# A change to a kernel

A Trainium2 kernel in Tile. Each change is traced through the code before it is run; then its result is given, and at the end why.

## The inputs

From the reference program:

~~~python
D_MODEL = 1024
BATCH = 1
SEQ = 1024
DEPTH = 2
DEC_BATCH = 8
DEC_SEQ = 1
PAST_LEN = 8192
PAGE_SIZE = 128
N_HYB_LAYERS = (DEPTH + 1) // 2
N_SSM_LAYERS = DEPTH // 2
CONV_WIDTH = 4
CHUNK = 64
NORM_EPS = 1e-6
GDN_HEADS = 4
GDN_KEY_DIM = 128
GDN_VAL_DIM = 128
GDN_QKV_DIM = GDN_HEADS * (2 * GDN_KEY_DIM + GDN_VAL_DIM)
GDN_OUT_DIM = GDN_HEADS * GDN_VAL_DIM
RET_HEADS = 4
RET_KEY_DIM = 64
RET_VAL_DIM = 128
RET_OUT_DIM = RET_HEADS * RET_VAL_DIM
ROPE_BASE = 10000.0
HYB_MIX_DIM = GDN_OUT_DIM + RET_OUT_DIM
HYB_IN_SIZES = (GDN_QKV_DIM, GDN_OUT_DIM, GDN_HEADS, GDN_HEADS,
                RET_HEADS * RET_KEY_DIM, RET_HEADS * RET_KEY_DIM, RET_OUT_DIM, RET_OUT_DIM)
HYB_IN_DIM = sum(HYB_IN_SIZES)
SSM_INNER = 2 * D_MODEL
SSM_HEAD_DIM = 64
SSM_HEADS = SSM_INNER // SSM_HEAD_DIM
SSM_GROUPS = 4
SSM_HEADS_PER_GROUP = SSM_HEADS // SSM_GROUPS
SSM_STATE = 128
SSM_CONV_DIM = SSM_INNER + 2 * SSM_GROUPS * SSM_STATE
SSM_IN_DIM = sum(SSM_IN_SIZES)
~~~

The reference program's inputs, by name, type and shape:

~~~text
x_prompt: float32 [1, 1024, 1024]
x_sample: float32 [8, 1, 1024]
state_gdn: float32 [1, 8, 4, 128, 128]
state_gdn_conv: float32 [1, 8, 3, 1536]
state_ret: float32 [1, 8, 4, 64, 128]
state_ssm: float32 [1, 8, 32, 128, 64]
state_ssm_conv: float32 [1, 8, 3, 3072]
norm_mix: float32 [2, 1024]
norm_mlp: float32 [2, 1024]
norm_final: float32 [1024]
w_in_hyb: float32 [1, 1024, 3592]
gdn_conv_w: float32 [1, 4, 1536]
gdn_a_log: float32 [1, 4]
gdn_dt_bias: float32 [1, 4]
gdn_norm_w: float32 [1, 128]
ret_norm_w: float32 [1, 512]
w_out_hyb: float32 [1, 1024, 1024]
w_in_ssm: float32 [1, 1024, 5152]
ssm_conv_w: float32 [1, 4, 3072]
ssm_conv_b: float32 [1, 3072]
ssm_dt_bias: float32 [1, 32]
ssm_a_log: float32 [1, 32]
ssm_d: float32 [1, 32]
ssm_norm_w: float32 [1, 2048]
w_out_ssm: float32 [1, 2048, 1024]
mlp_w1: float32 [2, 1024, 4096]
mlp_w2: float32 [2, 4096, 1024]
~~~

## The kernel

This version passes the check below. Parts that the changes do not touch are left out, as marked.

~~~python
import math
from contextlib import ExitStack
import numpy as np
import concourse.bass as bass
import concourse.tile as tile
from concourse import mybir
F32 = mybir.dt.float32
F32R = mybir.dt.float32r
BF16 = mybir.dt.bfloat16
AF = mybir.ActivationFunctionType
ALU = mybir.AluOpType
AX = mybir.AxisListType
PSUM = bass.MemoryType.PSUM
P = 128
T = 1032
SEQ = 1024
NDEC = 8
NW = 344
# ... lines 19 to 43 left out
HF = 15
# ... lines 45 to 47 left out
for _n, _w in (("perm", 128), ("rdt", 512), ("qdec", 256), ("kdec", 4), ("gend", 2), ("gcol", 2), ("gam", 4),
               ("hmask", 2), ("bmask", 16)):
# ... lines 50 to 52 left out
class Kern:
    def __init__(self, ctx, tc, I, O):
        self.ctx, self.tc, self.nc, self.I, self.O = ctx, tc, tc.nc, I, O
        nc = self.nc
        self.cp = ctx.enter_context(tc.tile_pool(name="cp", bufs=1))
        self.wp = ctx.enter_context(tc.tile_pool(name="wp", bufs=1))
        self.xp = ctx.enter_context(tc.tile_pool(name="xp", bufs=1))
        self.pp = ctx.enter_context(tc.tile_pool(name="pp", bufs=1, space=PSUM))
        c0 = self.cp.tile([P, 516], F32, name="c0")
        nc.sync.dma_start(c0, I["c0"])
        self.ident = c0[:, 0:128]
# ... lines 64 to 68 left out
        nc.sync.dma_start(self.vec, I["vec"])
# ... lines 70 to 75 left out
    def pg(self, n=NW):
        return self.pp.tile([P, 512], F32, tag="g", name="pg", bufs=3)
    def pm(self):
        return self.pp.tile([P, 512], F32, tag="m", name="pm", bufs=3)
    def load_w(self, src, n, normw=None, lo_eng=None):
        nc = self.nc
        raw = self.wp.tile([P, 512], F32, tag="raw", name="raw", bufs=3)
        nc.sync.dma_start(raw[:, :n], src)
        if normw is not None:
            r3 = raw[:, :n].rearrange("p (k c) -> p k c", k=4)
            nc.gpsimd.tensor_tensor(out=r3, in0=r3, in1=normw.unsqueeze(2).to_broadcast([P, 4, n // 4]), op=ALU.mult)
        hi = self.wp.tile([P, 512], F32R, tag="hl", name="whi", bufs=6)
        lo = self.wp.tile([P, 512], F32R, tag="hl", name="wlo", bufs=6)
# ... lines 89 to 96 left out
    def gemm_tile(self, src, M, normw, evict):
        pss = [self.pg() for n in range(3)]
        for kh in range(2):
            hi, lo = self.load_w(src[:, kh * 4 * M:(kh + 1) * 4 * M], 4 * M, None if normw is None else normw[:, kh * 4:kh * 4 + 4])
            for n in range(3):
                for k4 in range(4):
                    k = kh * 4 + k4
                    s = slice(k4 * M, (k4 + 1) * M)
                    self.mm3(pss[n][:M, :NW], hi[:, s], lo[:, s], self.xh[k][:, NSL[n]], self.xl[k][:, NSL[n]],
                             k == 0, k == KT - 1)
        for n in range(3):
            evict(n, pss[n][:M, :NW])
    def gemm_flush(self, src, ah, al, evict):
        for m in range(8):
            hi, lo = self.load_w(src[m], 512, None, self.nc.gpsimd)
            for n in range(3):
                ps = self.pg()
# ... lines 114 to 132 left out
    def rsqrt(self, out, src, tp, name):
# ... lines 134 to 136 left out
        while len(v.shape) < len(sh):
            v = v.unsqueeze(2)
# ... lines 139 to 160 left out
    def load_x(self):
        nc, tc = self.nc, self.tc
        with tc.tile_pool(name="lx", bufs=1) as tp:
            ssq = tp.tile([P, T], F32, name="ssq0")
            for m in range(KT):
                xr = tp.tile([P, T], F32, tag="xr", name="xr", bufs=4)
                nc.sync.dma_start(xr, self.I["xT"][:, m, :])
# ... lines 168 to 170 left out
    def softplus(self, out, x, tp, tag, bufs=None):
# ... lines 172 to 209 left out
    def layer(self, l):
        tc = self.tc
        nk = 16 if l else 8
        with ExitStack() as es:
# ... lines 214 to 217 left out
            with tc.tile_pool(name=f"mix{l}", bufs=1, reuse_waits="tile") as gp:
# ... lines 219 to 228 left out
        raw = tp.tile([P, T], F32, tag="mraw", name="mraw", bufs=2)
# ... lines 230 to 236 left out
    def hyb_mixers(self, gp):
        nc, tc, I, O = self.nc, self.tc, self.I, self.O
        st = self.gdn_setup(gp)
        self.ret_setup(gp, st)
        wi = iter(range(28))
        def proj(dst, off=0):
            normw = self.V("mix0", 0, 8)
            def ev(n, ps):
                nc.vector.tensor_tensor(out=dst[:, off + n * NW:off + (n + 1) * NW], in0=ps, in1=self.rstd_bc[:, NSL[n]], op=ALU.mult)
            self.gemm_tile(I["wih"][next(wi)], 128, normw, ev)
        def gate(k):
            z = gp.tile([P, T], F32, tag="z", name="z", bufs=3)
            proj(z)
            self.silu2(z, 0.5, gp)
            nc.gpsimd.tensor_scalar(out=st["dz"][:, k, :], in0=z[:, SEQ:T], scalar1=1.0, scalar2=None, op0=ALU.mult)
            return z
        def head(h):
            feat = {}
            for i, kind in enumerate("qkv"):
                ti = i * 4 + h
                xc = gp.tile([P, 3 + T], F32, tag="xc", name="xc", bufs=2)
                nc.gpsimd.memset(xc[:, 0:3], 0.0)
                proj(xc, 3)
                nc.gpsimd.tensor_scalar(out=st["gco"][:, ti, :], in0=xc[:, 3 + 1021:3 + 1032], scalar1=1.0, scalar2=None, op0=ALU.mult)
                f = gp.tile([P, T], F32, tag="f", name="f" + kind, bufs=4)
                self.conv_silu(f, xc, st["gst"][:, ti], lambda i, ti=ti: st["cwh"][:, ti * 4 + i:ti * 4 + i + 1], None, gp)
                nc.gpsimd.tensor_scalar(out=st["dqkv"][:, i, h, :], in0=f[:, SEQ:T], scalar1=1.0, scalar2=None, op0=ALU.mult)
                feat[kind] = f
            feat["z"] = gate(h)
            self.gdn_head(gp, h, feat, st)
            nc.gpsimd.dma_start(self.spill[h], feat["z"][:, 0:SEQ])
        def ret(t):
            rr = []
            for i in range(2):
                f = gp.tile([P, T], F32, tag="f", name="rf", bufs=4)
                normw = self.V("mix0", 0, 8)
                raw = gp.tile([P, 3 + T], F32, tag="xc", name="xr", bufs=2)
                proj(raw)
# ... lines 275 to 281 stand in the diff
                    nc.gpsimd.tensor_tensor(out=f[:, NSL[n]], in0=raw[:, NSL[n]], in1=cs[:, 0, :], op=ALU.mult)
                    nc.vector.tensor_tensor(out=f[:, NSL[n]], in0=f[:, NSL[n]], in1=b, op=ALU.add)
                nc.gpsimd.tensor_scalar(out=st["drqk"][:, i, t, :], in0=f[:, SEQ:T], scalar1=1.0, scalar2=None, op0=ALU.mult)
                rr.append(f)
            vv = []
            for j in range(2):
                f = gp.tile([P, T], F32, tag="f", name="rv", bufs=4)
                proj(f)
# ... lines 290 to 295 stand in the diff
        head(0)
        head(1)
# ... lines 298 to 308 stand in the diff
        nc.sync.dma_start(c1f, I["c1"])
        c1 = gp.tile([P, 7 * 128], BF16, name="c1")
        nc.vector.tensor_copy(c1, c1f)
        mask = {b: c1[:, i * 128:(i + 1) * 128] for i, b in enumerate([1] + MASK_STEPS)}
        gst = gp.tile([P, 12, 3, NDEC], F32, name="gst")
        nc.sync.dma_start(gst, I["gconv"])
        gco = gp.tile([P, 12, 11], F32, name="gco")
        cwh = gp.tile([P, 48], F32, name="cwh")
        nc.vector.tensor_scalar(out=cwh, in0=self.V("gcw", 0, 48), scalar1=0.5, scalar2=None, op0=ALU.mult)
        gnh = gp.tile([P, 5], F32, name="gnh")
        nc.vector.tensor_scalar(out=gnh, in0=self.V("gnw", 0, 5), scalar1=0.5, scalar2=None, op0=ALU.mult)
        dqkv = gp.tile([P, 3, 4, NDEC], F32, name="dqkv")
        dz = gp.tile([P, 8, NDEC], F32, name="dz")
        normw = self.V("mix0", 0, 8)
        ba = gp.tile([8, T], F32, tag="row", name="ba")
        self.gemm_tile(I["wba"], 8, normw, lambda n, ps: nc.vector.tensor_tensor(
            out=ba[:, NSL[n]], in0=ps, in1=self.rstd_bc[:8, NSL[n]], op=ALU.mult))
        bt = gp.tile([P, 9, 8], F32, name="bt")
        nc.gpsimd.memset(bt, 0.0)
        pt = self.pm()
        for c in range(9):
            w = 128 if c < 8 else 8
            nc.tensor.transpose(pt[:w, c * 8:c * 8 + 8], ba[:, c * 128:c * 128 + w], self.ident[:8, :8])
        nc.scalar.copy(bt[:, 0:8, :], pt[:, 0:64].rearrange("p (c k) -> p c k", c=8))
        nc.scalar.copy(bt[:8, 8, :], pt[:8, 64:72])
        beta = gp.tile([P, 9, 4], F32, name="beta")
        nc.scalar.activation(beta, bt[:, :, 0:4], AF.Tanh, scale=0.5)
        nc.vector.tensor_scalar(out=beta, in0=beta, scalar1=0.5, scalar2=0.5, op0=ALU.mult, op1=ALU.add)
        ga = gp.tile([P, 9, 4], F32, name="ga")
        nc.vector.tensor_tensor(out=ga, in0=bt[:, :, 4:8], in1=self.V("gdtb", 0, 4).unsqueeze(1).to_broadcast([P, 9, 4]), op=ALU.add)
# ... lines 339 to 342 left out
        nc.vector.scalar_tensor_tensor(out=g, in0=g, scalar=-1.0, in1=ea.unsqueeze(1).to_broadcast([P, 9, 4]), op0=ALU.mult, op1=ALU.mult)
# ... lines 344 to 374 left out
    def ps2(self):
        return self.pp.tile([P, 512], F32, tag="s", name="ps", bufs=2)
    def gdn_head(self, gp, h, feat, st):
        nc = self.nc
        v, a, g, t = nc.vector, nc.scalar, nc.gpsimd, nc.tensor
        ident = self.ident
        def half(name):
            return gp.tile([P, 4, 128], F32, tag="hf", name=name, bufs=HF)
        def pair(name):
            return gp.tile([P, 2, 128], F32, tag="xw", name=name, bufs=6)
        def bc(x, n=4):
            return x.unsqueeze(2).to_broadcast([P, n, 128])
        def b3(x, n=4):
            return x.unsqueeze(1).to_broadcast([P, n, 128])
        def v3(x):
            return x.rearrange("p (c k) -> p c k", k=128)
        B = []
        for bi in range(2):
# ... lines 393 to 395 left out
            for kind in "kqv":
# ... lines 397 to 399 left out
                if kind == "v":
                    V = half("V")
# ... lines 402 to 405 left out
                ss = gp.tile([P, 4], F32, tag="ss" + kind, name="ss" + kind, bufs=2)
                v.tensor_reduce(out=ss, in_=sq, axis=AX.X, op=ALU.add)
                v.tensor_scalar(out=ss, in0=ss, scalar1=EPS, scalar2=None, op0=ALU.add)
                rr = gp.tile([P, 4], F32, tag="rr" + kind, name="rr" + kind, bufs=2)
                self.rsqrt(rr, ss, gp, "rr")
# ... lines 411 to 416 left out
            for kind in "kq":
# ... lines 418 to 433 left out
            pk = self.pm()
            for j in range(4):
                t.matmul(pk[:, j * 128:(j + 1) * 128], lhsT=fT["k"][:, j, :], rhs=fT["k"][:, j, :], start=True, stop=True)
            for j in range(4):
                v.scalar_tensor_tensor(out=LT[:, j, :], in0=pk[:, j * 128:(j + 1) * 128], scalar=st["beta"][:, c0 + j, h:h + 1],
                                       in1=DT[:, j, :], op0=ALU.mult, op1=ALU.mult)
            pk = self.pm()
            for j in range(4):
                t.matmul(pk[:, j * 128:(j + 1) * 128], lhsT=fT["k"][:, j, :], rhs=fT["q"][:, j, :], start=True, stop=True)
            v.tensor_tensor(out=QD, in0=v3(pk), in1=DT, op=ALU.mult)
# ... lines 444 to 446 left out
            B.append(dict(V=V, Kd=Kd, kT=fT["k"], qT=fT["q"], LT=LT, QD=QD, XT=XT))
        units = [(B[bi], slice(2 * i, 2 * i + 2)) for bi in range(2) for i in range(2)]
        for b in MASK_STEPS:
            Xs, Ws = [], []
            for u, s in units:
# ... lines 452 to 456 left out
                Xs.append(X)
            for (u, s), X in zip(units, Xs):
# ... lines 459 to 463 left out
                Ws.append(W)
# ... lines 465 to 469 left out
        S = None
        for bi in range(2):
            u = B[bi]
# ... lines 473 to 475 left out
            for j in range(4):
# ... lines 477 to 480 left out
                if S is not None:
                    t.matmul(p1[:, 0:128], lhsT=u["kT"][:, j, :], rhs=S, start=True, stop=True)
                    t.matmul(p1[:, 128:256], lhsT=u["qT"][:, j, :], rhs=S, start=True, stop=True)
# ... lines 484 to 496 left out
                Sn = gp.tile([P, 128], F32, tag="S", name="S", bufs=3)
                if S is not None:
                    v.scalar_tensor_tensor(out=Sn, in0=S, scalar=col("egend"), in1=p3[:, 0:128], op0=ALU.mult, op1=ALU.add)
# ... lines 500 to 503 left out
                S = Sn
            sq = gp.tile([P, 4, 128], F32, tag="Y", name="sqy", bufs=3)
            a.activation(sq, Y, AF.Square)
            ss = gp.tile([P, 4], F32, tag="ssy", name="ssy", bufs=2)
            v.tensor_reduce(out=ss, in_=sq, axis=AX.X, op=ALU.add)
            v.tensor_scalar(out=ss, in0=ss, scalar1=1.0 / 128, scalar2=EPS, op0=ALU.mult, op1=ALU.add)
            rr = gp.tile([P, 4], F32, tag="rry", name="rry", bufs=2)
            self.rsqrt(rr, ss, gp, "rry")
# ... lines 512 to 517 left out
        nc.sync.dma_start(self.O["pgdn"][h], S)
    def gdn_decode(self, gp, st):
        nc = self.nc
        v, a, g, t = nc.vector, nc.scalar, nc.gpsimd, nc.tensor
        ident = self.ident
        dq, dz = st["dqkv"], st["dz"]
        def small(name, sh):
            return gp.tile(sh, F32, name=name)
        sq = small("dsq", [P, 2, 32])
        a.activation(sq, dq[:, 0:2].rearrange("p i h b -> p i (h b)"), AF.Square)
        ps = self.pm()
        t.matmul(ps[:64, 0:56], lhsT=sq.rearrange("p i k -> p (i k)"), rhs=self.ones[:, :56], start=True, stop=True)
        rs = small("drs", [64, 1])
        v.tensor_scalar(out=rs, in0=ps[:64, 0:1], scalar1=EPS, scalar2=None, op0=ALU.add)
        self.rsqrt(rs, rs, gp, "drs")
        v.tensor_scalar(out=rs[0:32], in0=rs[0:32], scalar1=128.0 ** -0.5, scalar2=None, op0=ALU.mult)
        ps = self.pm()
        t.matmul(ps[:, 0:64], lhsT=rs[:, 0:1].to_broadcast([64, P]), rhs=ident[:64, :64], start=True, stop=True)
        kq = small("dkq", [P, 32, 2])
        for i in range(2):
            v.tensor_tensor(out=kq[:, :, 1 - i], in0=ps[:, i * 32:i * 32 + 32], in1=dq[:, i].rearrange("p h b -> p (h b)"), op=ALU.mult)
        bg = small("dbg2", [8, 2, 4, 8])
        for i, src in enumerate((st["beta"], st["g"])):
            v.tensor_tensor(out=bg[:, i], in0=src[:8, 8, :].unsqueeze(2).to_broadcast([8, 4, 8]),
                            in1=ident[:8, :8].unsqueeze(1).to_broadcast([8, 4, 8]), op=ALU.mult)
        ps = self.pm()
        t.matmul(ps[:, 0:64], lhsT=self.ones[:8, :], rhs=bg.rearrange("p i h b -> p (i h b)"), start=True, stop=True)
        be = small("dbe", [P, 32])
        v.tensor_copy(be, ps[:, 0:32])
        eg = small("deg", [P, 32])
        a.activation(eg, ps[:, 32:64], AF.Exp)
        pr = small("dpr", [P, 32])
        v.tensor_tensor(out=pr, in0=kq[:, :, 0], in1=kq[:, :, 1], op=ALU.mult)
        pqk = self.pm()
        t.matmul(pqk[:, 0:32], lhsT=self.ones, rhs=pr, start=True, stop=True)
        S, pks = [], self.ps2()
        for h in range(4):
            s = gp.tile([P, 8, 128], F32, tag="f", name="dS", bufs=4)
            nc.sync.dma_start(s, self.I["gstate"][h])
            S.append(s)
            for b in range(8):
                i = h * 8 + b
                t.matmul(pks[:, 2 * i:2 * i + 2], lhsT=s[:, b, :], rhs=kq[:, i, :], start=True, stop=True)
        pk3 = pks[:, 0:64].rearrange("p (i k) -> p i k", k=2)
        d = small("dd", [P, 32])
        v.tensor_tensor(out=d, in0=pk3[:, :, 0], in1=eg, op=ALU.mult)
        v.tensor_tensor(out=d, in0=dq[:, 2].rearrange("p h b -> p (h b)"), in1=d, op=ALU.subtract)
        v.tensor_tensor(out=d, in0=d, in1=be, op=ALU.mult)
        y = small("dy", [P, 32])
        v.tensor_tensor(out=y, in0=pk3[:, :, 1], in1=eg, op=ALU.mult)
        y2 = small("dy2", [P, 32])
        v.tensor_tensor(out=y2, in0=pqk[:, 0:32], in1=d, op=ALU.mult)
        v.tensor_tensor(out=y, in0=y, in1=y2, op=ALU.add)
        pt = self.pm()
        t.transpose(pt[:32, 0:128], d, ident)
        t.transpose(pt[:32, 128:256], kq[:, :, 0], ident)
        dkT = small("dkT", [32, 256])
        a.copy(dkT, pt[:32, 0:256])
        for h in range(4):
            dm = gp.tile([32, 8, 128], F32, tag="z", name="dm", bufs=3)
            v.tensor_tensor(out=dm, in0=dkT[:, 0:128].unsqueeze(1).to_broadcast([32, 8, 128]),
                            in1=ident[:32, h * 8:h * 8 + 8].unsqueeze(2).to_broadcast([32, 8, 128]), op=ALU.mult)
            g.tensor_tensor(out=S[h], in0=S[h], in1=eg[:, h * 8:h * 8 + 8].unsqueeze(2).to_broadcast([P, 8, 128]), op=ALU.mult)
            for i in range(2):
                po = self.pm()
                t.matmul(po, lhsT=dkT[:, 128:256], rhs=dm[:, i * 4:i * 4 + 4, :].rearrange("p b v -> p (b v)"), start=True, stop=True)
                v.tensor_tensor(out=S[h][:, i * 4:i * 4 + 4, :], in0=S[h][:, i * 4:i * 4 + 4, :],
                                in1=po.rearrange("p (b v) -> p b v", b=4), op=ALU.add)
            nc.gpsimd.dma_start(self.O["sgdn"][h], S[h])
        self.decode_norm(gp, y, st["gnh"], [0] * 4, dz, 0, False)
    def decode_norm(self, gp, y, wh, wcols, dz, k0, centre):
        nc = self.nc
        v, a, t = nc.vector, nc.scalar, nc.tensor
        n = f"dn{k0}"
        if centre:
            pm = self.pm()
            t.matmul(pm[:, 0:32], lhsT=self.ones, rhs=y, start=True, stop=True)
            mean = gp.tile([P, 32], F32, name=n + "m")
            v.tensor_scalar(out=mean, in0=pm[:, 0:32], scalar1=1.0 / 128, scalar2=None, op0=ALU.mult)
            v.tensor_tensor(out=y, in0=y, in1=mean, op=ALU.subtract)
        sq = gp.tile([P, 32], F32, name=n + "s")
        a.activation(sq, y, AF.Square)
        ps = self.pm()
        t.matmul(ps[:32, 0:56], lhsT=sq, rhs=self.ones[:, :56], start=True, stop=True)
        rs = gp.tile([32, 1], F32, name=n + "r")
        v.tensor_scalar(out=rs, in0=ps[:32, 0:1], scalar1=1.0 / 128, scalar2=EPS, op0=ALU.mult, op1=ALU.add)
        self.rsqrt(rs, rs, gp, "dn")
        ps = self.pm()
        t.matmul(ps[:, 0:32], lhsT=rs[:, 0:1].to_broadcast([32, P]), rhs=self.ident[:32, :32], start=True, stop=True)
        v.tensor_tensor(out=y, in0=y, in1=ps[:, 0:32], op=ALU.mult)
        for h in range(4):
            v.scalar_tensor_tensor(out=self.dmix[:, k0 + h, :], in0=y[:, h * 8:h * 8 + 8], scalar=wh[:, wcols[h]:wcols[h] + 1],
                                   in1=dz[:, k0 + h, :], op0=ALU.mult, op1=ALU.mult)
    def ret_setup(self, gp, st):
        nc = self.nc
        c2 = gp.tile([P, RC_N], F32, name="c2")
        nc.sync.dma_start(c2, self.I["c2"])
        for n, (o, w) in RC.items():
            st[n] = c2[:, o:o + w]
        st["drqk"] = gp.tile([P, 2, 2, NDEC], F32, name="drqk")
        st["drv"] = gp.tile([P, 4, NDEC], F32, name="drv")
    def ret_pair(self, gp, t2, qf, kf, vf, gg, st):
        nc = self.nc
        v, a, g, t = nc.vector, nc.scalar, nc.gpsimd, nc.tensor
        ident = self.ident
        def half(name):
            return gp.tile([P, 4, 128], F32, tag="hf", name=name, bufs=HF)
        def v3(x):
            return x.rearrange("p (c k) -> p c k", k=128)
        S = None
        for bi in range(2):
# ... lines 629 to 634 left out
            v.tensor_tensor(out=kd.rearrange("p c (h k) -> p c h k", h=2), in0=pt.rearrange("p (c h k) -> p c h k", c=4, h=2),
                            in1=st["kdec"][:, 2 * t2:2 * t2 + 2].unsqueeze(1).unsqueeze(3).to_broadcast([P, 4, 2, 64]), op=ALU.mult)
            V = []
            for j2 in range(2):
# ... lines 639 to 641 left out
                V.append(half("rV"))
                a.copy(V[j2], v3(pt))
            qd = half("rqd")
            g.tensor_tensor(out=qd, in0=qf[:, cols].rearrange("p (c k) -> p c k", c=4),
                            in1=st["qdec"][:, t2 * 128:t2 * 128 + 128].unsqueeze(1).to_broadcast([P, 4, 128]), op=ALU.mult)
            M = []
            for j2 in range(2):
# ... lines 649 to 653 left out
                k = 2 * t2 + j2
                M.append(half("rM"))
                v.tensor_tensor(out=M[j2], in0=v3(p1), in1=st["rdt"][:, k * 128:k * 128 + 128].unsqueeze(1).to_broadcast([P, 4, 128]), op=ALU.mult)
            p2 = [self.ps2() for j2 in range(2)]
            for j in range(4):
                for j2 in range(2):
                    r = slice(64 * j2, 64 * j2 + 64)
                    o = p2[j2][:, j * 128:j * 128 + 128]
                    t.matmul(o, lhsT=M[j2][:, j, :], rhs=V[j2][:, j, :], start=True, stop=S is None)
                    if S is not None:
                        t.matmul(o, lhsT=qd[r, j, :], rhs=S[r, :], start=False, stop=True)
# ... lines 665 to 668 left out
                Sn = gp.tile([P, 128], F32, tag="S", name="rS", bufs=3)
                if S is None:
                    v.tensor_copy(Sn, p3[:, 0:128])
                else:
                    v.scalar_tensor_tensor(out=Sn, in0=S, scalar=st["gend"][:, t2:t2 + 1], in1=p3[:, 0:128], op0=ALU.mult, op1=ALU.add)
                S = Sn
            for j2 in range(2):
                k = 2 * t2 + j2
# ... lines 677 to 681 left out
                v.tensor_tensor(out=y, in0=yp, in1=mean.unsqueeze(2).to_broadcast([P, 4, 128]), op=ALU.subtract)
                sq = half("rsq")
                a.activation(sq, y, AF.Square)
                ss = gp.tile([P, 4], F32, tag="ssy", name="rss", bufs=2)
                v.tensor_reduce(out=ss, in_=sq, axis=AX.X, op=ALU.add)
                v.tensor_scalar(out=ss, in0=ss, scalar1=1.0 / 128, scalar2=EPS, op0=ALU.mult, op1=ALU.add)
                rr = gp.tile([P, 4], F32, tag="rry", name="rry", bufs=2)
                self.rsqrt(rr, ss, gp, "rry")
                g.tensor_tensor(out=y, in0=y, in1=rr.unsqueeze(2).to_broadcast([P, 4, 128]), op=ALU.mult)
                pt = self.ps2()
                for j in range(4):
                    t.transpose(pt[:, j * 128:(j + 1) * 128], y[:, j, :], ident)
                z = gg[j2][:, cols]
                v.scalar_tensor_tensor(out=z, in0=pt, scalar=st["gnh"][:, 1 + k:2 + k], in1=z, op0=ALU.mult, op1=ALU.mult)
        nc.sync.dma_start(self.O["pret"][t2], S)
    def ret_decode(self, gp, st):
        nc = self.nc
        v, a, g, t = nc.vector, nc.scalar, nc.gpsimd, nc.tensor
        ident = self.ident
        def small(name, sh):
            return gp.tile(sh, F32, name=name)
        qm, km = small("rqm", [P, 2, 2, 8]), small("rkm", [P, 2, 2, 8])
        for i, dst in enumerate((qm, km)):
            v.tensor_tensor(out=dst, in0=st["drqk"][:, i].unsqueeze(2).to_broadcast([P, 2, 2, 8]),
                            in1=st["hmask"].unsqueeze(1).unsqueeze(3).to_broadcast([P, 2, 2, 8]), op=ALU.mult)
        v.tensor_scalar(out=km, in0=km, scalar1=0.125, scalar2=None, op0=ALU.mult)
        pr = small("rpr", [P, 32])
        v.tensor_tensor(out=pr, in0=qm.rearrange("p t h b -> p (t h b)"), in1=km.rearrange("p t h b -> p (t h b)"), op=ALU.mult)
        pqk = self.pm()
        t.matmul(pqk[:, 0:32], lhsT=self.ones, rhs=pr, start=True, stop=True)
        pk = self.ps2()
        S = []
        for t2 in range(2):
            s = gp.tile([P, 8, 128], F32, tag="f", name="drS", bufs=4)
            nc.sync.dma_start(s, self.I["rstate"][t2])
            S.append(s)
            for b in range(8):
                o = t2 * 16 + b * 2
                t.matmul(pk[:, o:o + 2], lhsT=s[:, b, :], rhs=qm[:, t2, :, b], start=True, stop=True)
        y = small("rdy", [P, 4, 8])
        y2 = small("rdy2", [P, 32])
        drv = st["drv"].rearrange("p h b -> p (h b)")
        v.tensor_tensor(out=y2, in0=pqk[:, 0:32], in1=drv, op=ALU.mult)
        yf = y.rearrange("p h b -> p (h b)")
        v.tensor_tensor(out=y.rearrange("p (t h) b -> p t h b", t=2), in0=pk[:, 0:32].rearrange("p (t b h) -> p t h b", t=2, b=8, h=2),
                        in1=st["gam"].rearrange("p (t h) -> p t h", t=2).unsqueeze(3).to_broadcast([P, 2, 2, 8]), op=ALU.mult)
        v.tensor_tensor(out=yf, in0=yf, in1=y2, op=ALU.add)
        pt = self.pm()
        t.transpose(pt[:32, 0:128], drv, ident)
        t.transpose(pt[:32, 128:256], km.rearrange("p t h b -> p (t h b)"), ident)
        vk = small("rvk", [32, 256])
        a.copy(vk, pt[:32, 0:256])
        for t2 in range(2):
            dm = gp.tile([32, 8, 128], F32, tag="z", name="rdm", bufs=3)
            v.tensor_tensor(out=dm, in0=vk[:, 0:128].unsqueeze(1).to_broadcast([32, 8, 128]),
                            in1=st["bmask"][:32, t2 * 8:t2 * 8 + 8].unsqueeze(2).to_broadcast([32, 8, 128]), op=ALU.mult)
            for i in range(2):
                po = self.pm()
                t.matmul(po, lhsT=vk[:, 128:256], rhs=dm[:, i * 4:i * 4 + 4, :].rearrange("p b v -> p (b v)"), start=True, stop=True)
                ss = S[t2][:, i * 4:i * 4 + 4, :].rearrange("p b v -> p (b v)")
                v.scalar_tensor_tensor(out=ss, in0=ss, scalar=st["gcol"][:, t2:t2 + 1], in1=po, op0=ALU.mult, op1=ALU.add)
            nc.gpsimd.dma_start(self.O["sret"][t2], S[t2])
        self.decode_norm(gp, yf, st["gnh"], [1, 2, 3, 4], st["dz"], 4, True)
    def mlp(self, l, acc, last):
        nc, tc, I = self.nc, self.tc, self.I
        normw = self.V("mlp%d" % l, 0, 8)
        with tc.tile_pool(name=f"mlp{l}", bufs=1, reuse_waits="tile") as tp:
            ssq = tp.tile([P, T], F32, name="ssqm")
            parts = {}
            def up(t):
                hi = tp.tile([P, T], F32R, tag="a2", name="ahi", bufs=14)
                lo = tp.tile([P, T], F32R, tag="a2", name="alo", bufs=14)
                parts[t] = (hi, lo)
                def ev(n, ps):
                    s = NSL[n]
                    r = tp.tile([P, NW], F32, tag="r", name="r", bufs=4)
                    nc.vector.scalar_tensor_tensor(out=r, in0=ps, scalar=0.0, in1=self.rstd_bc[:, s], op0=ALU.max, op1=ALU.mult)
                    nc.scalar.activation(hi[:, s], r, AF.Square)
                    nc.gpsimd.tensor_tensor(out=r, in0=r, in1=r, op=ALU.mult)
                    nc.vector.tensor_tensor(out=lo[:, s], in0=r, in1=hi[:, s].bitcast(F32), op=ALU.subtract)
                self.gemm_tile(I["w1"][l, t], 128, normw, ev)
            def down(b):
                ks = range(4 * b, 4 * b + 4)
                def ev(m, n, ps):
                    s = acc[m][:, NSL[n]]
                    nc.vector.tensor_tensor(out=s, in0=s, in1=ps, op=ALU.add)
                    if b == HID // 4 - 1:
                        if last:
                            self.square_piece(m, n, s, ssq, tp)
                        else:
                            self.split_piece(m, n, s, ssq, tp)
                self.gemm_flush(I["w2"][l, b], [parts[k][0] for k in ks], [parts[k][1] for k in ks], ev)
# ... lines 774 to 781 left out
            if last:
                for m in range(KT):
                    y = tp.tile([P, T], F32, tag="a2", name="yo", bufs=14)
                    nc.vector.scalar_tensor_tensor(out=y, in0=acc[m], scalar=self.V("fin", m), in1=self.rstd_bc, op0=ALU.mult, op1=ALU.mult)
                    nc.sync.dma_start(self.O["yT"][:, m, :], y)
    def out_proj(self, name, nblk, order):
        nc, tc = self.nc, self.tc
        with tc.tile_pool(name="op" + name, bufs=1, reuse_waits="tile") as tp:
            ssq = tp.tile([P, T], F32, name="ssq" + name)
            for blk in range(nblk):
                parts = [self.load_mixed(k, tp, self.dmix[:, k, :]) for k in order[blk * 4:blk * 4 + 4]]
                def ev(m, n, ps, blk=blk):
# ... lines 794 to 802 left out
                self.gemm_flush(self.I[name][blk], [p[0] for p in parts], [p[1] for p in parts], ev)
            self.rstd_from(ssq, tp)
    def ssm_setup(self, gp):
        nc, I = self.nc, self.I
        st = {}
        gst = gp.tile([P, 24, 3, NDEC], F32, name="sst")
        nc.sync.dma_start(gst, I["sconv"])
# ... lines 810 to 815 left out
        nc.sync.dma_start(c3, I["c3"])
# ... lines 817 to 819 left out
        raw = gp.tile([32, T], F32, tag="row", name="dtraw", bufs=1)
        self.gemm_tile(I["wdt"], 32, self.V("mix1", 0, 8), lambda n, ps: nc.vector.tensor_tensor(
            out=raw[:, NSL[n]], in0=ps, in1=self.rstd_bc[:32, NSL[n]], op=ALU.mult))
        sh = [P, 9, 32]
        x = gp.tile(sh, F32, tag="hf", name="sx", bufs=SHF)
# ... lines 825 to 831 left out
        nc.vector.tensor_tensor(out=x, in0=x, in1=self.V("sdtb", 0, 32).unsqueeze(1).to_broadcast(sh), op=ALU.add)
        dt = gp.tile(sh, F32, name="dt")
        self.softplus(dt, x, gp, "hf", SHF)
        ea = gp.tile([P, 32], F32, name="sea")
        nc.scalar.activation(ea, self.V("salog", 0, 32), AF.Exp)
        g = gp.tile(sh, F32, tag="hf", name="sg", bufs=SHF)
        nc.vector.scalar_tensor_tensor(out=g, in0=dt, scalar=-1.0, in1=ea.unsqueeze(1).to_broadcast(sh), op0=ALU.mult, op1=ALU.mult)
# ... lines 839 to 849 left out
        nc.scalar.activation(egend.rearrange("p c h -> p (c h)"), pc[:, 256:512], AF.Exp)
        ghl = gp.tile([P, 8, 64], F32, tag="hf", name="sghl", bufs=SHF)
        ghr = gp.tile([P, 8, 32], F32R, tag="hf", name="sghr", bufs=SHF)
        nc.scalar.copy(ghr, gc)
        nc.scalar.copy(ghl[:, :, 0:32], ghr.bitcast(F32))
        nc.vector.tensor_tensor(out=ghl[:, :, 32:64], in0=gc, in1=ghr.bitcast(F32), op=ALU.subtract)
        grow = gp.tile([64, SEQ], F32R, tag="row", name="sgrow", bufs=1)
        for half in range(2):
            pt = self.pm()
            for j in range(4):
                nc.tensor.transpose(pt[:64, j * 128:(j + 1) * 128], ghl[:, half * 4 + j, :], self.ident)
            nc.scalar.copy(grow[:, half * 512:half * 512 + 512], pt[:64, :])
        sel = gp.tile([64, 32], F32R, name="ssel")
        nc.vector.tensor_tensor(out=sel, in0=self.ident[:64, 0:32], in1=self.ident[:64, 32:64], op=ALU.add)
        gd = gp.tile([8, 8, 32], F32, tag="hf", name="gd", bufs=SHF)
        nc.vector.tensor_tensor(out=gd, in0=g[:8, 8, :].unsqueeze(1).to_broadcast([8, 8, 32]),
                                in1=self.ident[:8, :8].unsqueeze(2).to_broadcast([8, 8, 32]), op=ALU.mult)
        pd = self.pm()
        nc.tensor.matmul(pd[:, 0:256], lhsT=self.ones[:8, :], rhs=gd.rearrange("p b h -> p (b h)"), start=True, stop=True)
        egb = gp.tile([P, 8, 32], F32, name="egb")
        nc.scalar.activation(egb.rearrange("p b h -> p (b h)"), pd[:, 0:256], AF.Exp)
        pt = self.pm()
        nc.tensor.transpose(pt[:32, 0:8], dt[:8, 8, :], self.ident[:8, :8])
        nc.tensor.transpose(pt[:32, 8:16], g[:8, 8, :], self.ident[:8, :8])
        dg = gp.tile([32, 16], F32, name="dgd")
        nc.scalar.copy(dg, pt[:32, 0:16])
        st.update(dt=dt, gc=gc, kdf=kdf, egend=egend, grow=grow, sel=sel, egb=egb, dg=dg)
        return st
# ... lines 878 to 895 stand in the diff
            B = gp.tile([P, T], F32, tag="bc", name="B", bufs=3)
# ... lines 897 to 913 stand in the diff
        nc = self.nc
        v, a, t = nc.vector, nc.scalar, nc.tensor
        ps = self.ps2()
        pv = ps[:, 0:504].rearrange("p (c k) -> p c k", c=9)
        for c in range(9):
            w = 128 if c < 8 else 8
            cs = slice(c * 128, c * 128 + w)
            sq = gp.tile([P, 4, 128], F32, tag="hf", name="nsq", bufs=SHF)
            a.activation(sq[:, :, 0:w], x[:, :, cs], AF.Square)
            nc.gpsimd.tensor_tensor(out=sq[:, 0:2, 0:w], in0=sq[:, 0:2, 0:w], in1=sq[:, 2:4, 0:w], op=ALU.add)
            nc.gpsimd.tensor_tensor(out=sq[:, 0, 0:w], in0=sq[:, 0, 0:w], in1=sq[:, 1, 0:w], op=ALU.add)
            t.matmul(pv[:w, c, :], lhsT=sq[:, 0, 0:w], rhs=self.ones[:, :56], start=True, stop=True)
        rs = gp.tile([P, 9], F32, tag="nrs", name="nrs", bufs=2)
        for sl, w in ((slice(0, 8), 128), (slice(8, 9), 8)):
            v.tensor_scalar(out=rs[:w, sl], in0=pv[:w, sl, 0], scalar1=1.0 / 512, scalar2=EPS, op0=ALU.mult, op1=ALU.add)
            self.rsqrt(rs[:w, sl], rs[:w, sl], gp, "nrs")
        for half in range(2):
            cols = slice(half * 512, half * 512 + 512)
            pb = self.ps2()
            for j in range(4):
                c = half * 4 + j
                t.matmul(pb[:, j * 128:(j + 1) * 128], lhsT=rs[:, c:c + 1].to_broadcast([P, P]), rhs=self.ident, start=True, stop=True)
            for i in range(4):
                v.scalar_tensor_tensor(out=x[:, i, cols], in0=x[:, i, cols], scalar=self.V("snw", g * 4 + i), in1=pb, op0=ALU.mult, op1=ALU.mult)
        pb = self.ps2()
        t.matmul(pb[:, 0:8], lhsT=rs[:8, 8:9].to_broadcast([8, P]), rhs=self.ident[:8, :8], start=True, stop=True)
        for i in range(4):
            v.scalar_tensor_tensor(out=self.dmix[:, g * 4 + i, :], in0=x[:, i, SEQ:T], scalar=self.V("snw", g * 4 + i), in1=pb[:, 0:8], op0=ALU.mult, op1=ALU.mult)
    def ssd_group(self, gp, g, x, B, C, st):
        nc = self.nc
        v, a, gs, t = nc.vector, nc.scalar, nc.gpsimd, nc.tensor
        ident = self.ident
        hs = slice(g * 8, g * 8 + 8)
        def half(name):
            return gp.tile([P, 512], F32, tag="hf", name=name, bufs=SHF)
        def h64(ap):
            return ap.unsqueeze(2).to_broadcast([P, 8, 64])
# ... lines 951 to 953 left out
        v.tensor_copy(selg, st["sel"][:, hs].bitcast(F32).unsqueeze(2).to_broadcast([64, 8, 64]))
        selg = selg.rearrange("p h k -> p (h k)")
        self.ssd_decode(gp, g, x, B, C, st, half, selg)
        S = None
        for u in range(4):
# ... lines 959 to 961 left out
            for j in range(2):
# ... lines 963 to 970 left out
                xdt.append(xd)
                xd2.append(x2)
# ... lines 973 to 975 left out
            for j in range(2):
                cc = slice((c0 + j) * 128, (c0 + j + 1) * 128)
                t.transpose(pt[:, j * 128:(j + 1) * 128], B[:, cc], ident)
                t.matmul(pt[:, 256 + j * 128:256 + (j + 1) * 128], lhsT=B[:, cc], rhs=C[:, cc], start=True, stop=True)
            a.copy(bt, pt[:, 0:256].rearrange("p (c k) -> p c k", c=2))
            v.tensor_tensor(out=sc, in0=pt[:, 256:512].rearrange("p (c k) -> p c k", c=2),
                            in1=st["causal"].unsqueeze(1).to_broadcast([P, 2, 128]), op=ALU.mult)
# ... lines 983 to 993 left out
            for j in range(2):
                a.activation(E[j], E[j], AF.Exp, scale=-1.0)
                (v if j else gs).tensor_tensor(out=E[j], in0=E[j], in1=sc[:, j, :].unsqueeze(1).to_broadcast([P, 8, 128]), op=ALU.mult)
# ... lines 997 to 1005 left out
            for j in range(2):
# ... lines 1007 to 1015 left out
                if S is not None:
                    pi = self.ps2()
                    for i in range(4):
                        t.matmul(pi[:, i * 128:(i + 1) * 128], lhsT=S[:, i * 128:(i + 1) * 128], rhs=C[:, cc], start=True, stop=True)
# ... lines 1020 to 1025 left out
                Sn = gp.tile([P, 512], F32, tag="S", name="S", bufs=2)
                if S is None:
                    v.tensor_copy(Sn, pS)
                else:
                    gs.tensor_tensor(out=v64(Sn), in0=v64(S), in1=h64(st["egend"][:, c, hs]), op=ALU.mult)
                    v.tensor_tensor(out=Sn, in0=Sn, in1=pS, op=ALU.add)
                S = Sn
        nc.gpsimd.dma_start(self.O["pssm"][g], S)
    def ssd_decode(self, gp, g, x, B, C, st, half, selg):
        nc = self.nc
        v, a, gs, t = nc.vector, nc.scalar, nc.gpsimd, nc.tensor
        ident = self.ident
# ... lines 1038 to 1041 left out
        Bd, Cd = B[:, dec], C[:, dec]
# ... lines 1043 to 1050 left out
        v.tensor_tensor(out=cm, in0=st["eye8"], in1=Cd.unsqueeze(1).to_broadcast([P, 8, 8]), op=ALU.mult)
# ... lines 1052 to 1075 left out
        v.tensor_tensor(out=b24, in0=pt[:24, 0:128].unsqueeze(1).to_broadcast([24, 8, 128]),
                        in1=st["rows24"][:24, :].unsqueeze(2).to_broadcast([24, 8, 128]), op=ALU.mult)
        pc = self.ps2()
        for b in range(8):
            s = half("dS")
            nc.sync.dma_start(s, self.I["sstate"][g, b])
            t.matmul(pc[:8, :], lhsT=cm[:, b, :], rhs=s, start=b == 0, stop=b == 7)
            gs.tensor_tensor(out=s.rearrange("p (h k) -> p h k", h=8), in0=s.rearrange("p (h k) -> p h k", h=8),
                             in1=st["egb"][:, b, g * 8:g * 8 + 8].unsqueeze(2).to_broadcast([P, 8, 64]), op=ALU.mult)
            po = self.pm()
            t.matmul(po, lhsT=b24[:, b, :], rhs=x24, start=True, stop=True)
            v.tensor_tensor(out=s, in0=s, in1=po, op=ALU.add)
            nc.gpsimd.dma_start(self.O["sssm"][g, b], s)
# ... lines 1089 to 1095 left out
        v.tensor_tensor(out=xd, in0=xd, in1=pcb[:, 0:8].unsqueeze(1).to_broadcast([P, 4, 8]), op=ALU.mult)
# ... lines 1097 to 1099 left out
def build(tc, I, O):
    with ExitStack() as ctx:
        k = Kern(ctx, tc, I, O)
# ... lines 1103 to 1105 left out
def const_arrays():
# ... lines 1107 to 1132 left out
    put("gcol", np.exp(lg[hh]))
# ... lines 1134 to 1136 left out
    put("bmask", ((j[:, None, None] // 16 == np.arange(2)[None, :, None]) & (j[:, None, None] % 8 == np.arange(8)[None, None, :])).astype(f))
# ... lines 1138 to 1148 left out
def pack(inp):
# ... lines 1150 to 1164 left out
    d["gstate"] = A["state_gdn"][0].transpose(1, 2, 0, 3)
    d["rstate"] = A["state_ret"][0].reshape(NDEC, 2, P, P).transpose(1, 2, 0, 3)
# ... lines 1167 to 1172 left out
    d["wis"] = np.stack([tile_m(w, c) for c in cols])
# ... lines 1174 to 1201 left out
OUTS = {"yT": (P, KT, T), "pgdn": (4, P, P), "gco": (P, 12, 11), "gsto": (P, 12, 3, NDEC), "pret": (2, P, P),
        "pssm": (4, P, 512), "sco": (P, 24, 11), "ssto": (P, 24, 3, NDEC), "sgdn": (4, P, NDEC, P),
        "sret": (2, P, NDEC, P), "sssm": (4, NDEC, P, 512)}
def unpack(r):
# ... lines 1206 to 1211 left out
    gp, gs = conv(r["gco"], r["gsto"], 1536)
    sp, ss = conv(r["sco"], r["ssto"], 3072)
    out += [r["pgdn"][None, None], gp, r["pret"].reshape(1, 1, 4, 64, P),
            r["pssm"].reshape(4, P, 8, 64).transpose(0, 2, 1, 3).reshape(1, 1, 32, P, 64), sp,
            r["sgdn"].transpose(2, 0, 1, 3)[None], gs,
            r["sret"].transpose(2, 0, 1, 3).reshape(1, NDEC, 4, 64, P),
            r["sssm"].reshape(4, NDEC, P, 8, 64).transpose(1, 0, 3, 2, 4).reshape(1, NDEC, 32, P, 64), ss]
    return tuple(np.ascontiguousarray(o) for o in out)
def kernel(**inputs):
# ... lines 1221 to 1224 left out
    I = {n: nc.dram_tensor(n, a.shape, mybir.dt.from_np(a.dtype), kind="ExternalInput").ap() for n, a in arrays.items()}
    O = {n: nc.dram_tensor("o_" + n, s, F32, kind="ExternalOutput").ap() for n, s in OUTS.items()}
    with tile.TileContext(nc) as tc:
        build(tc, I, O)
    r = run_bass_kernel_spmd(nc, [arrays], core_ids=[0]).results[0]
    return unpack({n: r["o_" + n] for n in OUTS})
~~~

## The check

Each version is built for the chip and then run in the instruction-level simulator with its race detector on. The run must end, and the outputs must be finite and agree with the reference within bounds. A version can fail by a data race, a semaphore race, a deadlock, NaN or inf, wrong values, a read of memory that it has not written, or a refusal by the build. The simulator fills memory that was never written with NaN and refuses most reads of bytes that still belong to an earlier tile. Tile gives a tile its slot at its first write; tiles of one tag take their slots in the order in which the code first writes them, while other ready work may be reordered; a deadlock over slots is found when the kernel is built. The race detector takes semaphore waits and drains, with what follows from them, as order. Queue order serves between TensorE's matmuls and transposes, except in the row-tile case below; on another engine it does not order a compute instruction's write after an earlier compute instruction's read, whatever the distance. It also counts as data races, when nothing orders them, two engines on one PSUM bank and 32-partition quadrant, reads included; two matmuls from different row tiles of one tiling mode into one bank and quadrant; and two Pool instructions in which different Q7 cores both read or both write the same 16 partitions, the cores being counted from each operand's start partition. A wait on an engine's compute instruction covers its earlier compute instructions. Most reads of SBUF or PSUM bytes last written under another tensor's name are refused, padding included.

## Change 1, to the kernel above

~~~diff
--- before.py
+++ after.py
@@ -275,7 +275,7 @@
                 for n in range(3):
                     cs = gp.tile([P, 2, NW], F32, tag="cs", name="cs", bufs=2)
                     nc.sync.dma_start(cs, I["rope"][n])
-                    pp = self.pm()
+                    pp = self.pg()
                     nc.tensor.matmul(pp[:, :NW], lhsT=st["perm"], rhs=raw[:, NSL[n]], start=True, stop=True)
                     b = gp.tile([P, NW], F32, tag="rb", name="rb", bufs=1)
                     nc.vector.tensor_tensor(out=b, in0=pp[:, :NW], in1=cs[:, 1, :], op=ALU.mult)
@@ -290,6 +290,8 @@
                 nc.gpsimd.tensor_scalar(out=st["drv"][:, 2 * t + j, :], in0=f[:, SEQ:T], scalar1=1.0, scalar2=None, op0=ALU.mult)
                 vv.append(f)
             gg = [gate(4 + 2 * t + j) for j in range(2)]
+            if t == 1:
+                self.ret_decode(gp, st)
             self.ret_pair(gp, t, rr[0], rr[1], vv, gg, st)
             for j in range(2):
                 nc.gpsimd.dma_start(self.spill[4 + 2 * t + j], gg[j][:, 0:SEQ])
@@ -298,11 +300,10 @@
         ret(0)
         head(2)
         head(3)
-        ret(1)
         nc.sync.dma_start(O["gco"], st["gco"])
         nc.sync.dma_start(O["gsto"], st["gst"])
         self.gdn_decode(gp, st)
-        self.ret_decode(gp, st)
+        ret(1)
     def gdn_setup(self, gp):
         nc, tc, I, O = self.nc, self.tc, self.I, self.O
         c1f = gp.tile([P, 7 * 128], F32, tag="f", name="c1f", bufs=4)
@@ -878,18 +879,17 @@
     def ssm_mixers(self, gp):
         nc, I, O = self.nc, self.I, self.O
         st = self.ssm_setup(gp)
-        wi = iter(range(40))
         normw = self.V("mix1", 0, 8)
         def conv_tile(dst, ti):
             xc = gp.tile([P, 3 + T], F32, tag="xc", name="sxc", bufs=2)
             nc.gpsimd.memset(xc[:, 0:3], 0.0)
             def ev(n, ps):
                 nc.vector.tensor_tensor(out=xc[:, 3 + n * NW:3 + (n + 1) * NW], in0=ps, in1=self.rstd_bc[:, NSL[n]], op=ALU.mult)
-            self.gemm_tile(I["wis"][next(wi)], 128, normw, ev)
+            self.gemm_tile(I["wis"][ti // 4 * 10 + ti % 4 if ti < 16 else ti % 4 * 10 + ti // 4], 128, normw, ev)
             nc.gpsimd.tensor_scalar(out=st["gco"][:, ti, :], in0=xc[:, 3 + 1021:3 + 1032], scalar1=1.0, scalar2=None, op0=ALU.mult)
             self.conv_silu(dst, xc, st["gst"][:, ti], lambda i: st["cwh"][:, ti * 4 + i:ti * 4 + i + 1],
                            st["cwh"][:, 96 + ti:97 + ti], gp)
-        for g in range(4):
+        def xbc(g):
             x = gp.tile([P, 4, T], F32, tag="x", name="x", bufs=2)
             for i in range(4):
                 conv_tile(x[:, i, :], g * 4 + i)
@@ -897,17 +897,24 @@
             conv_tile(B, 16 + g)
             C = gp.tile([P, T], F32, tag="bc", name="C", bufs=3)
             conv_tile(C, 20 + g)
-            self.ssd_group(gp, g, x, B, C, st)
+            return x, B, C
+        def gates(g, x):
             for i in range(4):
                 z = gp.tile([P, T], F32, tag="z", name="sz", bufs=2)
                 def ev(n, ps, z=z):
                     nc.vector.scalar_tensor_tensor(out=z[:, NSL[n]], in0=ps, scalar=0.5, in1=self.rstd_bc[:, NSL[n]], op0=ALU.mult, op1=ALU.mult)
-                self.gemm_tile(I["wis"][next(wi)], 128, normw, ev)
+                self.gemm_tile(I["wis"][g * 10 + 6 + i], 128, normw, ev)
                 self.silu2(z, 1.0, gp)
                 nc.gpsimd.tensor_tensor(out=x[:, i, :], in0=x[:, i, :], in1=z, op=ALU.mult)
             self.ssd_norm(gp, g, x)
             for i in range(4):
                 nc.gpsimd.dma_start(self.spill[g * 4 + i], x[:, i, 0:SEQ])
+        cur = xbc(0)
+        for g in range(4):
+            self.ssd_group(gp, g, *cur, st)
+            nxt = xbc(g + 1) if g < 3 else None
+            gates(g, cur[0])
+            cur = nxt
         nc.sync.dma_start(O["sco"], st["gco"])
         nc.sync.dma_start(O["ssto"], st["gst"])
     def ssd_norm(self, gp, g, x):
~~~

### Trace

**Step 1. The diff in order.**
- Hunk 1: in `ret`, `pp` moves from tag "m" (3 PSUM slots) to tag "g" (3 slots).
- Hunk 2: for t == 1, `self.ret_decode(gp, st)` is called after `rr`, `vv`, `gg` are made and before `ret_pair`. Tags touched: "f" (4), "z" (3), "m" (3), "s" (2).
- Hunk 3: `ret(1)` moves behind the `gco`/`gsto` stores and `gdn_decode`; the old trailing `ret_decode` is removed.
- Hunk 4: the `wis` iterator is replaced by an index formula; the group loop becomes `xbc`.
- Hunk 5: `gates` is split out, and `xbc(g + 1)` is written between `ssd_group(g)` and `gates(g)`. Tags "x" (2), "bc" (3), "z" (2).

**Step 2. Hunk 1, tag "g".** `gemm_tile` takes three `pg` tiles, and its `evict` reads all three before `proj(raw)` returns in code order. Then come three `pp` tiles, n = 0, 1, 2, each written by one matmul and read by the multiply into `b`. No `pp` tile waits on a later `pg` tile: `b` needs only "rb" and `cs`, both released by work written before the next gemm. The matmul writes `pp[:, :NW]`, 344 columns, within one 2 KiB bank, and only `pp[:, :NW]` is read. Closed by `out=b, in0=pp[:, :NW]`.

**Step 3. Hunk 3, order of weights and of state.** The `wi` calls were made in the order head 0, head 1, ret 0, head 2, head 3, ret 1. `gdn_decode` draws nothing from `wi`, so the numbers stay the same. `gdn_decode` reads `dqkv` for all h and `dz` 0 to 3; `gate(h)` in `head(3)` has written the last of these. `gco` is written only in `head`, so its store after `head(3)` is complete. Its four `dS` tiles in "f" are written before the four "f" tiles of `ret(1)`, and their users end with the `sgdn` stores, which do not need `ret(1)`. The move of `ret(1)` in this hunk gives no fault.

**Step 4. Hunk 2, are the values ready?** `ret_decode` reads `drqk[:, :, t]` for t = 0 and 1, `drv` 0 to 3 and `dz` 4 to 7. At t = 1 these are written by `st["drqk"][:, i, t, :]`, `st["drv"][:, 2 * t + j, :]` and `gate(4 + 2 * t + j)`, all above the call. The data are present, so the question is only about slots.

**Step 5. Tag "f" at the call.** Tiles written by `ret(1)` before the call: `rf` (i = 0), `rf` (i = 1), `rv` (j = 0), `rv` (j = 1). That is four tiles under `bufs=4`. All four are passed on: `self.ret_pair(gp, t, rr[0], rr[1], vv, gg, st)`. So none can be released before its last reader in `ret_pair`. `ret_decode` then has `s = gp.tile([P, 8, 128], F32, tag="f", name="drS", bufs=4)` and a load into it: a fifth and a sixth "f" tile. Their first write needs a slot that only `ret_pair` can give back.
This alone is no cycle, since other ready work may be reordered: could `ret_pair` run ahead of the waiting load?

**Step 6. Tag "s" between the two.** In `ret_decode`, `pk = self.ps2()` has as its first write `t.matmul(pk[:, o:o + 2], lhsT=s[:, b, :], ...)`, which reads `drS`. In `ret_pair`, `p2 = [self.ps2() for j2 in range(2)]` is of the same tag and written later in the code. Tiles of one tag are first written in code order, so `p2` cannot be written before `pk`, and `pk` cannot be written before `drS` is loaded. `p2` of bi = 0 is therefore stuck behind the "f" slot.

**Step 7. Tag "m" as a second path.** "m" tiles of `ret_decode` in order, up to the fourth `po`: `pqk`, `pt`, then `po` for (t2, i) = (0,0), (0,1), (1,0), (1,1). `pqk` is released after `y2`, and `pt` after `a.copy(vk, ...)`; neither needs `drS`. The first three `po` tiles can then fill the 3 slots, but each one's only reader is `v.scalar_tensor_tensor(out=ss, in0=ss, ..., in1=po, ...)` with `ss` in `S[t2]`, a `drS`. Without `drS` none is released, and the fourth `po` gets no slot. Any "m" tile of `ret_pair` comes after that fourth `po`, so it is stuck too.
The "z" tag adds one detail: `gg` holds two of three slots; `rdm` for t2 = 0 takes the third, and `rdm` for t2 = 1 follows once both `po` matmuls have read the first. That one closes without `ret_pair`.

**Step 8. Can an "f" tile still be released inside `ret_pair`?** The last reads of the four tiles are in the trip bi = 1. For `qf`, the printed `g.tensor_tensor(out=qd, in0=qf[:, cols]...` reads it in both trips. In bi = 1 that `qd` is an "hf" tile. "hf" tiles written in bi = 0 include `kd`, `V`, `V`, `qd`, `M`, `M` and later `sq = half("rsq")`. That `sq` is the square of `y`, and `y` is computed from the output in `p2` (its intermediate lines 677-681 are left out). So in code order bi = 0's `rsq` is first written before bi = 1's `qd`, and it needs `p2`, which step 6 leaves stuck. `HF = 15` does not help, as the hold is the order of first writes rather than the number of slots.
For `kf` and `vf`, lines 629-634 and 639-641 are left out, so the tag of the transposes' `pt` is not printed. Under "m" or "s" they are stuck already in bi = 0. In any case `kd` and `V` of bi = 1 are "hf" tiles behind the same `rsq`, so their PSUM tiles could not be drained.

**Step 9. The cycle written out.** Load of `drS` → a release of `rr` or `vv` → reads in bi = 1 of `ret_pair` → `rsq` of bi = 0 → `p2` of bi = 0 → first write of `pk` → load of `drS`. In the earlier version `ret_decode` followed the whole of `ret_pair`, so the "f" slots were freed by work already ahead of it.

**Step 10. Hunks 4 and 5, briefly.** Index check: ti = 0 gives 0; ti = 7 gives 1*10 + 3 = 13; ti = 15 gives 33; ti = 16 + g gives g*10 + 4; ti = 20 + g gives g*10 + 5; gates give g*10 + 6 to g*10 + 9. These are the iterator's old numbers. Tag "x": x(0) and x(1) fill two slots; x(2) is written after `gates(0, ...)` and its spills, so x(0) can go. Tag "bc": B(0), C(0), then B(1) in the third slot and C(1) in one freed by `ssd_group(0)`, whose instructions all come earlier. `gates` never reads B or C. The last trip has `nxt = None`, unused afterwards. No cycle here.

**Step 11. Weighing.** Values, operand rules and the SSM reordering raise nothing. The fault in hunk 2 does not depend on timing: six "f" tiles over four slots, with the two shared PSUM tags tying the holders behind the waiter. It should appear when slots are assigned, before any simulation. The forecast is a deadlock found by the build, at the `drS` load of `ret_decode` inside `ret(1)`. The left-out lines of `ret_pair` leave small doubt.

Verdict before the run: it deadlocks (chance of passing: 4 in 100).

### Result

The version deadlocked.

~~~text
DeadlockException: Deadlock detected!
Tile drS_6451 (needed by I-6452, InstDMACopy from kernel.py::717) is waiting for a slot of tag 'f' of pool 'mix0' (bufs=4); all of that tag's slots are held by rf_5815, rf_5934, rv_6053, rv_6147.
Tile whi_6944 (needed by I-6946, InstTensorCopy from kernel.py::89) is waiting for a slot of tag 'hl' of pool 'wp' (bufs=6); all of that tag's slots are held by whi_6791, whi_6842, whi_6893, wlo_6792, wlo_6843, wlo_6894.
Tile raw_7095 (needed by I-7096, InstDMACopy from kernel.py::83) is waiting for a slot of tag 'raw' (without tag= or offset=, a tile's tag is its name) of pool 'wp' (bufs=3); all of that tag's slots are held by raw_6942, raw_6993, raw_7044.
Tile pm_6495 (needed by I-6496, InstMatmult from kernel.py::741) is waiting for a slot of tag 'm' of pool 'pp' (bufs=3); all of that tag's slots are held by pm_6483, pm_6486, pm_6492.
If the tiles on a line above must be live at the same time, raise bufs= for their tag or give some of them another tag.
  line 1234, in kernel: with tile.TileContext(nc) as tc:
~~~

## Trying a fix

Steps 5 to 9 found it: `drS_6451` waits in I-6452 while `rf_5815`, `rf_5934`, `rv_6053` and `rv_6147` hold all four "f" slots. `pm_6495` is step 7's fourth `po`. Tag "xc" has two slots, whose last users, the rotary `raw` tiles, are finished before the call.

~~~diff
--- before.py
+++ after.py
@@ -714,5 +714,5 @@
         S = []
         for t2 in range(2):
-            s = gp.tile([P, 8, 128], F32, tag="f", name="drS", bufs=4)
+            s = gp.tile([P, 8, 128], F32, tag="xc", name="drS", bufs=2)
             nc.sync.dma_start(s, self.I["rstate"][t2])
             S.append(s)
~~~

The two `drS` tiles take the "xc" slots of the two `raw` tiles, whose readers are all written earlier and need nothing from `ret_pair`. Then `pk`, the four `po` and the second `rdm` all close before `ret_pair`. A `drS` row has 1024 elements against 1035 in `xc`, so no slot grows and no space is added. The waits on "hl" and "raw" look like consequences. A left-out user of "xc" or a hidden fault in the SSM half is the remaining risk. Chance of passing: 90 in 100.

The patched version passed the check.

The run confirms that the build no longer stops and that the outputs are within bounds; the patched version was not run on a chip. The patch cures the fault and keeps all five hunks of the change. Each `drS` load now waits for the last reader of an "xc" tile, the rotary `raw`. The reordering in the SSM half passed only together with the rest.

## Why change 1 failed

**Rule** (from the check's text): a tile gets its slot at its first write, and tiles of one tag are first written in code order. A tile beyond `bufs` therefore needs a release by work that does not itself wait for that tile.

Before the change the `ret_decode` call stood after both calls of `ret`. The last readers of the "f" tiles, in `ret_pair`, were then ahead of the `drS` loads and waited for none of them.

On a chip. The build stops while the instructions are being ordered, so no program exists and nothing reaches a chip.

The trace in hindsight. Steps 5 and 7 decided it, and the message bears out both counts.

Step 6's block on "s" is sound from the printed lines, but the message names no "s" tile. Step 8 rests partly on left-out lines: it takes `kd` as an "hf" tile although its allocation is not printed, and its link from `y` to `p2` runs through unprinted lines. Its closing argument for `kf` and `vf` also has a gap: a PSUM tile that cannot be drained does not by itself keep the transposes that fill it from reading them.

The failing result settles that `ret_pair` does not free the "f" slots. Step 10 found no cycle in the SSM reordering, and the patched version, which contains that reordering, passed.

To carry over. When a call is moved ahead of the consumer of tiles already made, count the live tiles of each tag it allocates. Then check whether the consumer shares any other tag with the moved call, since first writes in code order can hold the consumer behind it.
